# A change to a kernel

A Trainium2 kernel in Tile for eight cores. Each change is traced through the code before it is run; then its result is given, and at the end why.

## The inputs

From the reference program:

~~~python
D_MODEL = 2048
BATCH = 1
SEQ = 512
DEPTH = 1
N_META = 16
W_A = D_MODEL
H_A = 16
HD_A = W_A // H_A
CONV_A = 4
LRU_C = 8.0
W_B = D_MODEL
CONV_B = 31
EPS = 1e-6
SPLIT_SIZES = (W_A, W_A, W_B, W_B, W_B, D_MODEL, D_MODEL)
N_IN = sum(SPLIT_SIZES)
SPLIT_IDX = tuple(int(v) for v in np.cumsum(SPLIT_SIZES)[:-1])
kernel_name = "hybrid_rglru_conformer_conv_block"
_drawn_inputs = setup_float32
def setup_float32(seed: int = 0) -> dict:
    key = jax.random.key(0)
    ks = jax.random.split(key, 24)
    f32 = jnp.float32
    nrm = lambda k, shape, s: (jax.random.normal(k, shape, f32) * s).astype(f32)
    x = jax.random.normal(ks[0], (BATCH, SEQ, D_MODEL), f32)
    meta = nrm(ks[1], (N_META, D_MODEL), 1.0)
    norm_g = 1.0 + nrm(ks[2], (DEPTH, D_MODEL), 0.05)
    w_in = nrm(ks[3], (DEPTH, D_MODEL, N_IN), D_MODEL ** -0.5)
    conv_a_w = nrm(ks[4], (DEPTH, CONV_A, W_A), CONV_A ** -0.5)
    conv_a_b = nrm(ks[5], (DEPTH, W_A), 0.02)
    w_rg = nrm(ks[6], (DEPTH, H_A, HD_A, HD_A), HD_A ** -0.5)
    b_rg = nrm(ks[7], (DEPTH, W_A), 0.02)
    w_ig = nrm(ks[8], (DEPTH, H_A, HD_A, HD_A), HD_A ** -0.5)
    b_ig = nrm(ks[9], (DEPTH, W_A), 0.02)
    a_c = jax.random.uniform(ks[10], (DEPTH, W_A), f32, 0.9, 0.999)
    s = a_c ** (1.0 / LRU_C)
    lru_lambda = jnp.log(s) - jnp.log1p(-s)
    conv_b_w = nrm(ks[11], (DEPTH, CONV_B, W_B), CONV_B ** -0.5)
    conv_b_b = nrm(ks[12], (DEPTH, W_B), 0.02)
    ln_b_g = 1.0 + nrm(ks[13], (DEPTH, W_B), 0.05)
    ln_b_b = nrm(ks[14], (DEPTH, W_B), 0.02)
    w_proj_a = nrm(ks[15], (DEPTH, W_A, D_MODEL), W_A ** -0.5)
    w_proj_b = nrm(ks[16], (DEPTH, W_B, D_MODEL), W_B ** -0.5)
    w_out = nrm(ks[17], (DEPTH, D_MODEL, D_MODEL), D_MODEL ** -0.5)
    final_g = 1.0 + nrm(ks[18], (D_MODEL,), 0.05)
    return {"x": x, "meta": meta, "norm_g": norm_g, "w_in": w_in,
            "conv_a_w": conv_a_w, "conv_a_b": conv_a_b, "w_rg": w_rg, "b_rg": b_rg,
            "w_ig": w_ig, "b_ig": b_ig, "lru_lambda": lru_lambda,
            "conv_b_w": conv_b_w, "conv_b_b": conv_b_b, "ln_b_g": ln_b_g, "ln_b_b": ln_b_b,
            "w_proj_a": w_proj_a, "w_proj_b": w_proj_b, "w_out": w_out, "final_g": final_g}
def setup_float32(seed=0):
    import zlib
    import numpy as np
    out = dict(_drawn_inputs(seed))
    spreads = {}
    factors = {'norm_g': 2.763,
     'b_rg': 32.829,
     'b_ig': 26.697,
     'conv_b_b': 8.0,
     'ln_b_g': 4.932,
     'ln_b_b': 8.0}
    for name, (base, spread) in spreads.items():
        noise = np.random.default_rng([zlib.crc32(name.encode()), seed]).standard_normal(out[name].shape)
        drawn = base * np.exp(spread * noise) if base else spread * noise
        out[name] = __import__('jax').numpy.asarray(drawn.astype(out[name].dtype))
    for name, factor in factors.items():
        out[name] = (out[name] * factor).astype(out[name].dtype)
    return out
def setup_inputs():
    return {k: jnp.asarray(v).astype(jnp.bfloat16) for k, v in setup_float32(0).items()}
~~~

## The kernel

This version passes the check below.

~~~python
import concourse.bass as bass
from concourse import mybir
from concourse.masks import make_identity
BF = mybir.dt.bfloat16
F32 = mybir.dt.float32
ACTF = mybir.ActivationFunctionType
ALU = mybir.AluOpType
SH = ("core_a", "core_b", "hbm")
EPS = 1e-6
def input_shard_spec():
    last2 = (None, SH)
    last3 = (None, None, SH)
    return {
        "x": (None, SH, None), "meta": (SH, None),
        "conv_a_w": last3, "conv_a_b": last2, "b_rg": last2, "b_ig": last2,
        "lru_lambda": last2, "conv_b_w": last3, "conv_b_b": last2,
        "ln_b_g": last2, "ln_b_b": last2,
        "w_rg": (None, SH, None, None), "w_ig": (None, SH, None, None),
        "w_proj_a": last3, "w_proj_b": last3, "w_out": last3,
        "final_g": (SH,),
    }
def kernel(tc, ins, outs):
    nc = tc.nc
    E = mybir.EngineType
    out = outs[0][0]
    x = ins["x"][0]
    w_in = ins["w_in"][0].rearrange("(k p) n -> p k n", p=128)
    pid = nc.sync.partition_id()
    mult, add, sub, amax = ALU.mult, ALU.add, ALU.subtract, ALU.max
    V, A, T = nc.vector, nc.scalar, nc.tensor
    scr_p = nc.dram_tensor("scr_p", [256, 544], BF).ap()
    scr_x = nc.dram_tensor("scr_x", [8, 64, 256], BF).ap()
    a2a_x = nc.dram_tensor("a2a_x", [512, 256], BF).ap()
    scr_y = nc.dram_tensor("scr_y", [2, 128], F32).ap()
    I32 = mybir.dt.int32
    NR = 4
    ND = 31 - 4 * NR
    with tc.sbuf_pool(name="sb", bufs=1) as sb, tc.sbuf_pool(name="wp", bufs=5) as wp, \
            tc.sbuf_pool(name="tmp", bufs=2) as tmp, tc.sbuf_pool(name="slot", bufs=7) as slot, \
            tc.psum_pool(name="ps", bufs=8) as pp:
        def bank(shape, dt=F32):
            return pp.tile(shape, dt, name="b")
        def sl16(rows=128, cols=2048):
            return slot.tile([128, 2160], BF, name="s")[0:rows, 0:cols]
        def sl32(n):
            return slot.tile([128, 2160], BF, name="s")[:].bitcast(F32)[:, 0:2 * n].rearrange("p (i t) -> p i t", i=2)
        g_rstd = sb.tile([128, 8, 66], F32, name="g_rstd")
        KP = [(0, 2), (2, 4), (4, 8), (8, 12), (12, 16)]
        g_x = [sb.tile([128, 8, 66 * (b - a)], BF, name=f"g_x{a}") for a, b in KP]
        g_st = sb.tile([128, 8, 8], F32, name="g_st")
        g_ya = [sb.tile([128, 8, 512], BF, name=f"g_ya{c}") for c in range(2)]
        g_yb = [sb.tile([128, 8, 512], BF, name=f"g_yb{c}") for c in range(2)]
        g_m = [sb.tile([128, 8, 256], BF, name=f"g_m{c}") for c in range(3)]
        g_m3 = [sb.tile([128, 8, 128], BF, name=f"g_m3{i}") for i in range(2)]
        g_f = [sb.tile([128, 8, 129], F32, name=f"g_f{c}") for c in range(3)]
        g_f3 = [sb.tile([128, 8, 128], BF, name=f"g_f3{i}") for i in range(2)]
        g_s3 = sb.tile([128, 8, 2], F32, name="g_s3")
        dsts = [g_rstd, g_st, g_s3] + g_x + g_ya + g_yb + g_m + g_m3 + g_f + g_f3
        xown = sl16(66)
        gq = sb.tile([16, 128], BF, name="gq")
        prm = sb.tile([11 + ND, 256], BF, name="prm")
        wrg = sb.tile([128, 2, 128], BF, name="wrg")
        wig = sb.tile([128, 2, 128], BF, name="wig")
        fg = sb.tile([128, 256], BF, name="fg")
        def wpart(t, s, k0, k1):
            nc.sync.dma_start(out=t[:, k0:k1, :], in_=w_in[:, k0:k1, bass.ds(pid * 256 + 2048 * s, 256)])
        wt = {}
        def wnew(n):
            wt[n] = wp.tile([128, 16, 256], BF, name="w")
            return wt[n]
        def wproj(n, src):
            nc.sync.dma_start(out=wnew(n)[:], in_=ins[src][0].rearrange("(k p) n -> p k n", p=128))
        with tc.collective(replica_groups=[list(range(8))], shared_outs=[t[:] for t in dsts] + [a2a_x], sems=23) as cc, \
                tc.manual_schedule(engines={E.PE, E.DVE, E.Activation, E.Pool, E.SP}):
            nsem = [0]
            def gather(dst, src):
                i = nsem[0]
                nsem[0] += 1
                inc = cc.remote_dma_broadcast_einops(dst[:], src, remote_sem=cc.sems[i],
                                                     repeat="R p f -> S p R f")
                cc.wait_inc(cc.sems[i], inc, acquire=[dst[:]])
            nc.sync.dma_start(out=xown[0:64, 0:512], in_=x[:, 0:512])
            A.dma_start(out=gq[:], in_=ins["norm_g"][0].rearrange("(k p) -> k p", p=128))
            A.dma_start(out=xown[64:66, :], in_=ins["meta"][:, :])
            A.dma_start(out=xown[0:64, 512:2048], in_=x[:, 512:2048])
            vecs = ["conv_a_b", "b_rg", "b_ig", "lru_lambda", "conv_b_b", "ln_b_g", "ln_b_b"]
            def vec(eng, j):
                eng.dma_start(out=prm[4 + j:5 + j, :], in_=ins[vecs[j]][:, :])
            A.dma_start(out=prm[0:4, :], in_=ins["conv_a_w"][0])
            A.dma_start(out=prm[11:11 + ND, :], in_=ins["conv_b_w"][0, 4 * NR:31, :])
            w = wnew("gb")
            for q in range(2):
                wpart(w, 3, 4 * q, 4 * q + 4)
            wz = tmp.tile([128, 512], BF, name="zz")
            V.memset(wz[:], 0.0)
            ident = sb.tile([128, 128], BF, name="ident")
            make_identity(nc, ident[:])
            onesf = sb.tile([66, 128], F32, name="onesf")
            V.memset(onesf[:], 1.0)
            onec = sb.tile([128, 1], BF, name="onec")
            V.memset(onec[:], 1.0)
            epsc = sb.tile([128, 1], F32, name="epsc")
            V.memset(epsc[:], EPS)
            identf = sb.tile([66, 66], F32, name="identf")
            V.tensor_copy(identf[:], ident[0:66, 0:66])
            E4 = sb.tile([128, 32], BF, name="E4")
            for j in range(4):
                V.tensor_copy(E4[32 * j:32 * j + 32, :], ident[32 * j:32 * j + 32, 32 * j:32 * j + 32])
            A.preload_act_table(ACTF.Sqrt)
            p = sb.tile([128, 2, 544], BF, name="p")
            xaz = sb.tile([128, 2, 531], BF, name="xaz")
            nc.gpsimd.memset(p[:, :, 0:14], 0.0)
            nc.gpsimd.memset(p[:, :, 542:544], 0.0)
            nc.gpsimd.memset(xaz[:, :, 0:3], 0.0)
            for j in range(4):
                vec(nc.gpsimd, j)
            warm = bank([128, 512])
            for _ in range(7):
                T.matmul(warm[:], wz[:, 0:128], wz[:], start=True, stop=True)
            gT = sb.tile([128, 16], BF, name="gT")
            send = sl16(128, 1056).rearrange("p (k t) -> p k t", k=16)
            gps = bank([128, 16], BF)
            T.transpose(gps[:], gq[:], ident[0:16, 0:16])
            V.tensor_copy(gT[:], gps[:])
            for q, (k0, k1) in enumerate(KP):
                n = k1 - k0
                tp = bank([128, n, 66], BF)
                for d in range(n):
                    T.transpose(tp[:, d, :], xown[:, 128 * (k0 + d):128 * (k0 + d) + 128], ident[0:66, 0:66])
                V.tensor_tensor(send[:, k0:k1, :], tp[:],
                                gT[:, k0:k1].unsqueeze(2).broadcast_to([128, n, 66]), mult)
                gather(g_x[q], send[:, k0:k1, :].rearrange("p k t -> p (k t)"))
                if q in (1, 4):
                    nc.sync.dma_start(out=scr_y[0:1, 0:33].bitcast(BF), in_=send[0:1, k0, :])
                if q == 1:
                    wpart(w, 3, 8, 12)
                    wpart(w, 3, 12, 16)
            wpart(wnew("vb"), 2, 0, 8)
            wpart(wt["vb"], 2, 8, 16)
            for n, sx in (("xa", 0), ("sa", 1)):
                wpart(wnew(n), sx, 0, 16)
            for _ in range(11):
                T.matmul(warm[:, 0:256], wz[:, 0:128], wz[:, 0:256], start=True, stop=True)
            ss = sb.tile([66, 1], F32, name="ss")
            rs0 = sb.tile([66, 1], F32, name="rs0")
            rs1 = sb.tile([66, 1], F32, name="rs1")
            diag = sb.tile([66, 66], F32, name="diag")
            rown = sb.tile([128, 66], F32, name="rown")
            A.activation(sl16(66), xown, ACTF.Square, accum_out=ss[:])
            A.activation(rs0[:], ss[:], ACTF.Sqrt, bias=epsc[0:66, :], scale=1.0 / 2048)
            for j in range(4, 7):
                vec(A, j)
            V.reciprocal(rs1[:], rs0[:])
            V.tensor_scalar(diag[:], identf[:], rs1[:], None, mult)
            def gx(k):
                q = [j for j in range(5) if KP[j][0] <= k < KP[j][1]][0]
                return g_x[q], 66 * (k - KP[q][0])
            def hx(k, h):
                t, o = gx(k)
                return t[:, 4 * h:4 * h + 4, o:o + 66]
            def hfull(k):
                t, o = gx(k)
                return t[:, :, o:o + 64]
            pr = sb.tile([128, 2, 11 + ND], F32, name="pr")
            lam = pr[:, :, 7]
            sp4 = sb.tile([128, 2], F32, name="sp4")
            sp4n = sb.tile([128, 2], F32, name="sp4n")
            ab = sb.tile([128, 2], F32, name="ab")
            mx = sb.tile([128, 2], F32, name="mx")
            hb = sb.tile([128, 2, 2], F32, name="hb")
            def params():
                prps = bank([128, 2, 32], BF)
                for i in range(2):
                    T.transpose(prps[:, i, 0:11 + ND], prm[:, 128 * i:128 * i + 128], ident[0:11 + ND, 0:11 + ND])
                V.tensor_copy(pr[:], prps[:, :, 0:11 + ND])
                V.tensor_scalar(mx[:], lam, -1.0, 0.0, mult, amax)
                V.scalar_tensor_tensor(ab[:], lam, -1.0, lam, mult, amax)
                A.activation(ab[:], ab[:], ACTF.Exp, scale=-1.0)
                A.activation(ab[:], ab[:], ACTF.Ln, bias=1.0)
                V.tensor_tensor(sp4[:], ab[:], mx[:], add)
                V.tensor_scalar(sp4[:], sp4[:], 4.0, None, mult)
                V.tensor_scalar(sp4n[:], sp4[:], -1.0, None, mult)
                V.tensor_scalar(hb[:], pr[:, :, 5:7], 0.5, None, mult)
                V.tensor_scalar(pr[:, :, 11:11 + ND], pr[:, :, 11:11 + ND], 0.5, None, mult)
            gps4 = [[bank([128, 264]) for _ in range(2)] for _ in range(2)]
            for q, (k0, k1) in enumerate(KP):
                for i in range(2):
                    for h in range(2):
                        for k in range(k0, k1):
                            T.matmul(gps4[i][h][:], wt["gb"][:, k, 128 * i:128 * i + 128], hx(k, h),
                                     start=(k == 0), stop=(k == 15))
                if q == 3:
                    params()
                if q == 1:
                    rps = bank([128, 66])
                    T.matmul(rps[:], onesf[:], diag[:], start=True, stop=True)
                    V.tensor_copy(rown[:], rps[:])
                    gather(g_rstd, rown[:])
            nc.gpsimd.dma_start(out=wrg[:], in_=ins["w_rg"][0].rearrange("h i j -> i h j"))
            nc.gpsimd.dma_start(out=wig[:], in_=ins["w_ig"][0].rearrange("h i j -> i h j"))
            cw = sl16(8).rearrange("s (j n) -> s j n", j=4)[:, :, 0:256]
            V.memset(cw, 0.0)
            nc.gpsimd.dma_start(out=cw[0:7, :, :], in_=ins["conv_b_w"][0, 0:28, :].rearrange("(s j) n -> s j n", j=4))
            nc.gpsimd.dma_start(out=cw[7:8, 0:3, :], in_=ins["conv_b_w"][:, 28:31, :])
            nc.gpsimd.dma_start(out=fg[:], in_=ins["final_g"][:].partition_broadcast(128))
            cwq = sl16(8, 1024).rearrange("s (q j c) -> s q j c", q=8, j=4)
            nc.gpsimd.tensor_copy(cwq.rearrange("s q j c -> s j q c"), cw.rearrange("s j (q c) -> s j q c", c=32))
            def zfull(name, i):
                r = []
                for h in range(2):
                    ps = bank([128, 264])
                    for k in range(16):
                        T.matmul(ps[:], wt[name][:, k, 128 * i:128 * i + 128],
                                 hx(k, h), start=(k == 0), stop=(k == 15))
                    r.append(ps)
                return r
            def zmm(name, i, mid=None):
                ps = bank([128, 512])
                for k in range(16):
                    T.matmul(ps[:], wt[name][:, k, 128 * i:128 * i + 128],
                             hfull(k), start=(k == 0), stop=(k == 15))
                    if k == 7 and mid:
                        mid()
                return ps
            def evac(pss, dst):
                for h in range(2):
                    v = pss[h][:].rearrange("p (r t) -> p r t", r=4)
                    rs = g_rstd[:, 4 * h:4 * h + 4, :]
                    V.tensor_tensor(dst[:, 16 + 256 * h:272 + 256 * h].rearrange("p (r t) -> p r t", r=4),
                                    v[:, :, 0:64], rs[:, :, 0:64], mult)
                    V.tensor_tensor(dst[:, 8 * h:8 * h + 8].rearrange("p (r t) -> p r t", r=4),
                                    v[:, :, 64:66], rs[:, :, 64:66], mult)
            def evacp(pss, dst):
                for h in range(2):
                    V.tensor_tensor(dst[:, 264 * h:264 * h + 264], pss[h][:],
                                    g_rstd[:, 4 * h:4 * h + 4, :].rearrange("p r t -> p (r t)"), mult)
            def xmul(dst, ps):
                V.tensor_tensor(dst.rearrange("p (r t) -> p r t", r=8), ps[:].rearrange("p (r t) -> p r t", r=8),
                                g_rstd[:, :, 0:64], mult)
            tg = sl32(528)
            def gbpost(i):
                evacp(gps4[i], tg[:, i, :])
                A.activation(tg[:, i, :], tg[:, i, :], ACTF.Tanh, scale=0.5)
            gbpost(0)
            gbpost(1)
            vz = sl16(128, 1056).rearrange("p (i t) -> p i t", i=2)
            x4 = [None, None]
            def vbpost(vps, i):
                evacp(vps, vz[:, i, :])
                tv, vv = (t[:, i, :].rearrange("p (r t) -> p r t", r=8) for t in (tg, vz))
                V.scalar_tensor_tensor(p[:, i, 30:542].rearrange("p (r t) -> p r t", r=8), tv[:, :, 0:64], 1.0,
                                       vv[:, :, 0:64], add, mult)
                V.scalar_tensor_tensor(p[:, i, 14:30].rearrange("p (r t) -> p r t", r=8), tv[:, :, 64:66], 1.0,
                                       vv[:, :, 64:66], add, mult)
                nc.sync.dma_start(out=scr_p[128 * i:128 * i + 128, :], in_=p[:, i, :])
                x4[i] = sl16(128, 2160).rearrange("p (g t) -> p g t", g=4)
                for j in range(4):
                    nc.sync.dma_start(out=x4[i][32 * j:32 * j + 32, :, :],
                                in_=scr_p[128 * i:128 * i + 128, :].rearrange("(g c) t -> c g t", c=32)[:, :, j:j + 540])
            cacc = sb.tile([128, 2, 512], F32, name="cacc")
            def dtap(i, k):
                src = p[:, i, 4 * NR + k:4 * NR + k + 512]
                if k == 0:
                    A.activation(cacc[:, i, :], src, ACTF.Identity, bias=pr[:, i, 8:9], scale=pr[:, i, 11:12])
                else:
                    V.scalar_tensor_tensor(cacc[:, i, :], src, pr[:, i, 11 + k:12 + k], cacc[:, i, :], mult, add)
            vbpost(zfull("vb", 0), 0)
            dtap(0, 0)
            nc.sync.dma_start(out=scr_x.rearrange("s t f -> t s f"), in_=x.rearrange("t (s f) -> t s f", s=8))
            vps1 = zfull("vb", 1)
            early = min(5, ND)
            for k in range(1, early):
                dtap(0, k)
            wtps = bank([128, 8, 8], BF)
            for q in range(8):
                T.transpose(wtps[:, q, :], cwq[:, q, :, :].rearrange("s j c -> s (j c)"), ident[0:8, 0:8])
            wtab = sb.tile([128, 8 * NR], BF, name="wtab")
            lhsW = sb.tile([128, 8 * NR, 32], BF, name="lhsW")
            vbpost(vps1, 1)
            dtap(1, 0)
            V.tensor_scalar(wtab[:].rearrange("p (q s) -> p q s", q=8), wtps[:, :, 0:NR], 0.5, None, mult)
            nc.gpsimd.tensor_tensor(lhsW[:], E4[:].unsqueeze(1).broadcast_to([128, 8 * NR, 32]),
                                    wtab[:].unsqueeze(2).broadcast_to([128, 8 * NR, 32]), mult)
            for n, sx in (("sb", 4), ("ma", 5), ("mb", 6)):
                wpart(wnew(n), sx, 0, 16)
            yc = sb.tile([128, 2, 512], BF, name="yc")
            ysq = sb.tile([128, 2, 512], BF, name="ysq")
            order = []
            late = [(0, k) for k in range(early, ND)]
            for k in range(1, ND):
                order.append((1, k))
                if late:
                    order.append(late.pop(0))
            def dtaps(n):
                for _ in range(min(n, len(order))):
                    dtap(*order.pop(0))
            xc = sb.tile([128, 2, 528], BF, name="xc")
            accs = sl32(528)
            prod = sl32(528)
            def conva(xps, i):
                evac(xps, xaz[:, i, 3:531])
                A.activation(accs[:, i, :], xaz[:, i, 0:528], ACTF.Identity, bias=pr[:, i, 4:5], scale=pr[:, i, 0:1])
                for k in range(1, 4):
                    A.activation(prod[:, k % 2, :], xaz[:, i, k:k + 528], ACTF.Copy, scale=pr[:, i, k:k + 1])
                    nc.gpsimd.tensor_tensor(xc[:, i, :] if k == 3 else accs[:, i, :], accs[:, i, :],
                                            prod[:, k % 2, :], add)
            xps0 = zfull("xa", 0)
            dtaps(2)
            conva(xps0, 0)
            dtaps(7)
            conva(zfull("xa", 1), 1)
            dtaps(8)
            i = nsem[0]
            nsem[0] += 1
            inc = cc.remote_dma_broadcast_einops(a2a_x.flatten(), scr_x.flatten(), remote_sem=cc.sems[i],
                                                 rearrange="R (S c) -> S (R c)")
            cc.wait_inc(cc.sems[i], inc, acquire=[a2a_x])
            tr = sl32(528)
            ti = sl32(528)
            aa = sl32(528)
            wproj("pa", "w_proj_a")
            xres = sb.tile([128, 4, 256], BF, name="xres")
            cps = [bank([128, 512]) for _ in range(2)]
            for i in range(2):
                for s in range(NR):
                    for g in range(4):
                        q = 4 * i + g
                        T.matmul(cps[i][32 * g:32 * g + 32, :], lhsW[:, NR * q + s, :],
                                 x4[i][:, g, 4 * s:4 * s + 512], start=(s == 0), stop=(s == NR - 1),
                                 tile_position=(0, 32 * g))
            a2 = sl32(528)
            th = tr
            def gate_pre(ps):
                zz = tmp.tile([128, 512], BF, name="zz")
                t1 = tmp.tile([128, 512], F32, name="t1")
                xmul(zz[:], ps)
                A.activation(t1[:], zz[:], ACTF.Tanh, scale=0.5)
                return zz, t1
            def gate_post(r, i, zt):
                V.scalar_tensor_tensor(r[:, i, :], zt[1][:], 1.0, zt[0][:], add, mult)
            sa2 = sb.tile([128, 2, 512], BF, name="sa2")
            sb2 = sb.tile([128, 2, 512], BF, name="sb2")
            sa0 = zmm("sa", 0)
            for i in range(2):
                for (wg, dst, bi) in ((wrg, tr, 0), (wig, ti, 1)):
                    for h in range(2):
                        ps = bank([128, 264])
                        T.matmul(ps[:], wg[:, i, :], xc[:, i, 264 * h:264 * h + 264], start=True, stop=True)
                        A.activation(dst[:, i, 264 * h:264 * h + 264], ps[:], ACTF.Tanh,
                                     bias=hb[:, i, bi:bi + 1], scale=0.5)
            def lru1(i):
                A.activation(aa[:, i, :], tr[:, i, :], ACTF.Exp, bias=sp4n[:, i:i + 1], scale=sp4n[:, i:i + 1])
                A.activation(th[:, i, :], tr[:, i, :], ACTF.Tanh, bias=sp4[:, i:i + 1], scale=sp4[:, i:i + 1])
                A.activation(a2[:, i, :], aa[:, i, :], ACTF.Square)
                A.activation(th[:, i, :], th[:, i, :], ACTF.Relu)
                A.activation(a2[:, i, :], a2[:, i, :], ACTF.Identity, bias=1.0)
                A.activation(ti[:, i, :], ti[:, i, :], ACTF.Identity, bias=1.0)
                nc.gpsimd.tensor_tensor(a2[:, i, :], a2[:, i, :], th[:, i, :], mult)
                nc.gpsimd.tensor_tensor(ti[:, i, :], ti[:, i, :], xc[:, i, :], mult)
            zsa = [gate_pre(sa0)]
            dtaps(8)
            lru1(0)
            zsa.append(gate_pre(zmm("sa", 1)))
            wproj("pb", "w_proj_b")
            nc.sync.dma_start(out=xres[:], in_=a2a_x.rearrange("(c t) e -> t c e", t=128))
            lru1(1)
            for i in range(2):
                while any(t[0] == i for t in order):
                    dtaps(1)
                V.tensor_tensor(yc[:, i, :], cps[i][:], cacc[:, i, :], add)
                A.activation(ysq[:, i, :], yc[:, i, :], ACTF.Square)
            st = sb.tile([128, 8], F32, name="st")
            sps = bank([128, 4, 2])
            def lnstats():
                for c in range(4):
                    for j, src in enumerate((yc, ysq)):
                        for i in range(2):
                            T.matmul(sps[:, c, j:j + 1], src[:, i, 128 * c:128 * c + 128], onec[:],
                                     start=(i == 0), stop=(i == 1))
            sb0ps = zmm("sb", 0)
            sb1ps = zmm("sb", 1, lnstats)
            V.tensor_copy(st[:], sps[:].rearrange("p c j -> p (c j)"))
            gather(g_st, st[:])
            for i in range(2):
                gate_post(sa2, i, zsa[i])
            for i in range(2):
                A.activation(a2[:, i, :], a2[:, i, :], ACTF.Sqrt)
            A.preload_act_table(ACTF.Tanh)
            zsb = [gate_pre(sb0ps), gate_pre(sb1ps)]
            hh = sl32(528)
            for i in range(2):
                nc.gpsimd.tensor_tensor(ti[:, i, :], ti[:, i, :], a2[:, i, :], mult)
            sst = sb.tile([128, 8], F32, name="sst")
            mv = sb.tile([128, 4, 2], F32, name="mv")
            var = sb.tile([128, 4], F32, name="var")
            t4 = sb.tile([128, 4], F32, name="t4")
            rsm = sb.tile([128, 8], F32, name="rsm")
            rhi = sb.tile([128, 8], BF, name="rhi")
            rlo = sb.tile([128, 8], BF, name="rlo")
            V.tensor_reduce(sst[:], g_st[:].rearrange("p r f -> p f r"), mybir.AxisListType.X, add)
            V.tensor_scalar(mv[:].rearrange("p c j -> p (c j)"), sst[:], 1.0 / 2048, None, mult)
            mean, ex2 = mv[:, :, 0], mv[:, :, 1]
            V.tensor_tensor(var[:], mean, mean, mult)
            V.tensor_tensor(var[:], ex2, var[:], sub)
            V.tensor_scalar(var[:], var[:], 0.0, EPS, amax, add)
            y = rsm[:, 0:4]
            V.tensor_scalar(t4[:].bitcast(I32), var[:].bitcast(I32), 1, None, ALU.logical_shift_right)
            V.tensor_scalar(y.bitcast(I32), t4[:].bitcast(I32), -1, 0x5F3759DF, mult, add)
            for _ in range(2):
                V.scalar_tensor_tensor(t4[:], y, -0.5, y, mult, mult)
                V.tensor_tensor(t4[:], t4[:], var[:], mult)
                V.scalar_tensor_tensor(y, t4[:], 1.5, y, add, mult)
            V.tensor_tensor(rsm[:, 4:8], mean, y, mult)
            V.tensor_copy(rhi[:], rsm[:])
            V.tensor_tensor(rlo[:], rsm[:], rhi[:], sub)
            ya = sb.tile([128, 2, 2, 256], BF, name="ya")
            def yout(h):
                sl = slice(256 * h, 256 * h + 256)
                V.scalar_tensor_tensor(ya[:, h, :, :], hh[:, :, 16 + 256 * h:272 + 256 * h], 0.25,
                                       sa2[:, :, sl], mult, mult)
                gather(g_ya[h], ya[:, h, :, :].rearrange("p i t -> p (i t)"))
            for i in range(2):
                V.tensor_tensor_scan(hh[:, i, :], aa[:, i, :], ti[:, i, :], 0.0, mult, add)
            yout(0)
            rb = [bank([128, 512]) for _ in range(2)]
            def rbcast():
                for j in range(2):
                    for c in range(4):
                        for n, r in enumerate((rhi, rlo)):
                            T.matmul(rb[j][:, 128 * c:128 * c + 128],
                                     r[:, 4 * j + c:4 * j + c + 1].broadcast_to([128, 128]), ident[:],
                                     start=(n == 0), stop=(n == 1))
            tma = sl32(512)
            tmb = sl32(512)
            def mgate(t, i, ps):
                xmul(t[:, i, :], ps)
                A.activation(t[:, i, :], t[:, i, :], ACTF.Tanh, scale=0.5)
            ma0 = zmm("ma", 0)
            rbcast()
            ma1 = zmm("ma", 1)
            yb = sb.tile([128, 2, 2, 256], BF, name="yb")
            def lnout(h, between=None):
                v = tmp.tile([128, 2, 256], F32, name="v")
                tv = tmp.tile([128, 512], F32, name="t1")[:].rearrange("p (i t) -> p i t", i=2)
                sl = slice(256 * h, 256 * h + 256)
                V.tensor_tensor(v[:], yc[:, :, sl], rb[0][:, sl].unsqueeze(1).broadcast_to([128, 2, 256]), mult)
                V.tensor_tensor(v[:], v[:], rb[1][:, sl].unsqueeze(1).broadcast_to([128, 2, 256]), sub)
                if between:
                    between()
                for i in range(2):
                    A.activation(v[:, i, :], v[:, i, :], ACTF.Identity, bias=pr[:, i, 10:11], scale=pr[:, i, 9:10])
                A.activation(tv, v[:], ACTF.Tanh, scale=0.5)
                V.scalar_tensor_tensor(v[:], tv, 1.0, v[:], add, mult)
                V.scalar_tensor_tensor(yb[:, h, :, :], v[:], 0.25, sb2[:, :, sl], mult, mult)
                gather(g_yb[h], yb[:, h, :, :].rearrange("p i t -> p (i t)"))
            def silu_sb():
                for i in range(2):
                    gate_post(sb2, i, zsb[i])
            wproj("wo", "w_out")
            lnout(0, silu_sb)
            mgate(tma, 0, ma0)
            mgate(tma, 1, ma1)
            yout(1)
            mb0 = zmm("mb", 0)
            lnout(1)
            mgate(tmb, 0, mb0)
            mgate(tmb, 1, zmm("mb", 1))
            A.preload_act_table(ACTF.Sqrt)
            m1 = sl32(512)
            def PY(n, c, i):
                g = (g_ya, g_yb)[n == "pb"]
                hs = slice(128 * (c % 2), 128 * (c % 2) + 128)
                gy = g[c // 2][:].rearrange("p r (i t) -> p (r i) t", i=2)
                il = (0, 1) if i is None else (i,)
                ps = bank([128, len(il), 128])
                for j, ii in enumerate(il):
                    for k in range(16):
                        T.matmul(ps[:, j, :], wt[n][:, k, 128 * ii:128 * ii + 128], gy[:, k, hs],
                                 start=(k == 0), stop=(k == 15))
                return ps, slice(il[0], il[-1] + 1), slice(128 * c, 128 * c + 128)
            def PA(c):
                ps, il, sl = PY("pa", c, None)
                V.scalar_tensor_tensor(m1[:, il, sl], tma[:, il, sl], 1.0, ps[:], add, mult)
            def PB(c, i, dst):
                ps, il, sl = PY("pb", c, i)
                mm = tmp.tile([128, 2, 128], BF, name="mm")
                V.scalar_tensor_tensor(tmb[:, il, sl], tmb[:, il, sl], 1.0, ps[:], add, mult)
                V.tensor_tensor(mm[:, il, :], m1[:, il, sl], tmb[:, il, sl], add)
                gather(dst, mm[:, il, :].rearrange("p i t -> p (i t)"))
            def W(c):
                gm = g_m[c][:].rearrange("p r (i t) -> p (r i) t", i=2)
                ps = bank([128, 256])
                for k in range(16):
                    T.matmul(ps[:], gm[:, k, :], wt["wo"][:, k, :], start=(k == 0), stop=(k == 15))
                h = tmp.tile([128, 256], F32, name="h")
                V.scalar_tensor_tensor(h[:], ps[:], 0.5, xres[:, c, :], mult, add)
                pk = tmp.tile([128, 129], F32, name="pk")
                V.tensor_tensor(pk[:, 0:128].bitcast(BF), h[:], fg[:], mult)
                jk = tmp.tile([128, 256], BF, name="jk")
                A.activation(jk[:], h[:], ACTF.Square, accum_out=pk[:, 128:129])
                gather(g_f[c], pk[:])
            def F(c):
                fs = tmp.tile([128, 1], F32, name="fs")
                V.tensor_reduce(fs[:], g_f[c][:, :, 128:129].rearrange("p r o -> p (r o)"),
                                mybir.AxisListType.X, add)
                A.activation(fs[:], fs[:], ACTF.Sqrt, bias=epsc[:], scale=1.0 / 2048)
                V.reciprocal(fs[:], fs[:])
                o = sl16().rearrange("p (r f) -> p r f", r=8)
                for q in range(2):
                    rs = slice(4 * q, 4 * q + 4)
                    V.tensor_scalar(o[:, rs, :], g_f[c][:, rs, 0:128].bitcast(BF), fs[:], None, mult)
                    nc.sync.dma_start(out=out[128 * c:128 * c + 128, 1024 * q:1024 * q + 1024],
                                      in_=o[:, rs, :].rearrange("p r f -> p (r f)"))
            def W3():
                ss3 = tmp.tile([128, 2], F32, name="ss3")
                hs = tmp.tile([128, 256], F32, name="h")
                pk = tmp.tile([128, 2, 128], BF, name="pk3")
                jk = tmp.tile([128, 256], BF, name="jk")
                for e in range(2):
                    cs = slice(128 * e, 128 * e + 128)
                    ps = bank([128, 128])
                    for i in range(2):
                        for r in range(8):
                            T.matmul(ps[:], g_m3[i][:, r, :], wt["wo"][:, 2 * r + i, cs],
                                     start=(i == 0 and r == 0), stop=(i == 1 and r == 7))
                    V.scalar_tensor_tensor(hs[:, cs], ps[:], 0.5, xres[:, 3, cs], mult, add)
                    A.activation(jk[:, cs], hs[:, cs], ACTF.Square, accum_out=ss3[:, e:e + 1])
                    V.tensor_tensor(pk[:, e, :], hs[:, cs], fg[:, cs], mult)
                    if e == 1:
                        gather(g_s3, ss3[:])
                    gather(g_f3[e], pk[:, e, :])
            def F3():
                fs = tmp.tile([128, 1], F32, name="fs")
                V.tensor_reduce(fs[:], g_s3[:].rearrange("p r o -> p (r o)"), mybir.AxisListType.X, add)
                A.activation(fs[:], fs[:], ACTF.Sqrt, bias=epsc[:], scale=1.0 / 2048)
                V.reciprocal(fs[:], fs[:])
                o = sl16().rearrange("p (r e f) -> p r e f", r=8, e=2)
                V.tensor_scalar(o[:, :, 0, :], g_f3[0][:], fs[:], None, mult)
                for q, eng in ((0, nc.sync), (1, A)):
                    rs = slice(4 * q, 4 * q + 4)
                    V.tensor_scalar(o[:, rs, 1, :], g_f3[1][:, rs, :], fs[:], None, mult)
                    eng.dma_start(out=out[384:512, 1024 * q:1024 * q + 1024], in_=o[:, rs, :, :].rearrange("p r e f -> p (r e f)"))
            PA(0)
            PB(0, None, g_m[0])
            PA(1)
            PB(1, None, g_m[1])
            W(0)
            PA(2)
            F(0)
            W(1)
            PB(2, None, g_m[2])
            F(1)
            PA(3)
            for i in range(2):
                PB(3, i, g_m3[i])
            W(2)
            W3()
            F(2)
            F3()
~~~

## The check

Each version is built for the chip and then run in the instruction-level simulator with its race detector on. The run must end, and the outputs must be finite and agree with the reference within bounds. A version can fail by a data race, a semaphore race, a deadlock, NaN or inf, wrong values, a read of memory that it has not written, or a refusal by the build. The simulator fills memory that was never written with NaN and refuses most reads of bytes that still belong to an earlier tile. Tile gives a tile its slot at its first write; tiles of one tag take their slots in the order in which the code first writes them, while other ready work may be reordered; a deadlock over slots is found when the kernel is built.

## Change 1, to the kernel above

~~~diff
--- before.py
+++ after.py
@@ -168,6 +168,7 @@
             ab = sb.tile([128, 2], F32, name="ab")
             mx = sb.tile([128, 2], F32, name="mx")
             hb = sb.tile([128, 2, 2], F32, name="hb")
+            lnh = sb.tile([128, 2, 2], F32, name="lnh")
             def params():
                 prps = bank([128, 2, 32], BF)
                 for i in range(2):
@@ -181,6 +182,7 @@
                 V.tensor_scalar(sp4[:], sp4[:], 4.0, None, mult)
                 V.tensor_scalar(sp4n[:], sp4[:], -1.0, None, mult)
                 V.tensor_scalar(hb[:], pr[:, :, 5:7], 0.5, None, mult)
+                V.tensor_scalar(lnh[:], pr[:, :, 9:11], 0.5, None, mult)
                 V.tensor_scalar(pr[:, :, 11:11 + ND], pr[:, :, 11:11 + ND], 0.5, None, mult)
             gps4 = [[bank([128, 264]) for _ in range(2)] for _ in range(2)]
             for q, (k0, k1) in enumerate(KP):
@@ -271,16 +273,10 @@
             early = min(5, ND)
             for k in range(1, early):
                 dtap(0, k)
-            wtps = bank([128, 8, 8], BF)
-            for q in range(8):
-                T.transpose(wtps[:, q, :], cwq[:, q, :, :].rearrange("s j c -> s (j c)"), ident[0:8, 0:8])
             wtab = sb.tile([128, 8 * NR], BF, name="wtab")
             lhsW = sb.tile([128, 8 * NR, 32], BF, name="lhsW")
             vbpost(vps1, 1)
             dtap(1, 0)
-            V.tensor_scalar(wtab[:].rearrange("p (q s) -> p q s", q=8), wtps[:, :, 0:NR], 0.5, None, mult)
-            nc.gpsimd.tensor_tensor(lhsW[:], E4[:].unsqueeze(1).broadcast_to([128, 8 * NR, 32]),
-                                    wtab[:].unsqueeze(2).broadcast_to([128, 8 * NR, 32]), mult)
             for n, sx in (("sb", 4), ("ma", 5), ("mb", 6)):
                 wpart(wnew(n), sx, 0, 16)
             yc = sb.tile([128, 2, 512], BF, name="yc")
@@ -305,6 +301,12 @@
                     nc.gpsimd.tensor_tensor(xc[:, i, :] if k == 3 else accs[:, i, :], accs[:, i, :],
                                             prod[:, k % 2, :], add)
             xps0 = zfull("xa", 0)
+            wtps = bank([128, 8, 8], BF)
+            for q in range(8):
+                T.transpose(wtps[:, q, :], cwq[:, q, :, :].rearrange("s j c -> s (j c)"), ident[0:8, 0:8])
+            V.tensor_scalar(wtab[:].rearrange("p (q s) -> p q s", q=8), wtps[:, :, 0:NR], 0.5, None, mult)
+            nc.gpsimd.tensor_tensor(lhsW[:], E4[:].unsqueeze(1).broadcast_to([128, 8 * NR, 32]),
+                                    wtab[:].unsqueeze(2).broadcast_to([128, 8 * NR, 32]), mult)
             dtaps(2)
             conva(xps0, 0)
             dtaps(7)
@@ -341,13 +343,14 @@
             sa2 = sb.tile([128, 2, 512], BF, name="sa2")
             sb2 = sb.tile([128, 2, 512], BF, name="sb2")
             sa0 = zmm("sa", 0)
-            for i in range(2):
+            def gates(i):
                 for (wg, dst, bi) in ((wrg, tr, 0), (wig, ti, 1)):
                     for h in range(2):
                         ps = bank([128, 264])
                         T.matmul(ps[:], wg[:, i, :], xc[:, i, 264 * h:264 * h + 264], start=True, stop=True)
                         A.activation(dst[:, i, 264 * h:264 * h + 264], ps[:], ACTF.Tanh,
                                      bias=hb[:, i, bi:bi + 1], scale=0.5)
+            gates(0)
             def lru1(i):
                 A.activation(aa[:, i, :], tr[:, i, :], ACTF.Exp, bias=sp4n[:, i:i + 1], scale=sp4n[:, i:i + 1])
                 A.activation(th[:, i, :], tr[:, i, :], ACTF.Tanh, bias=sp4[:, i:i + 1], scale=sp4[:, i:i + 1])
@@ -360,7 +363,8 @@
             zsa = [gate_pre(sa0)]
             dtaps(8)
             lru1(0)
-            zsa.append(gate_pre(zmm("sa", 1)))
+            sa1 = zmm("sa", 1, lambda: gates(1))
+            zsa.append(gate_pre(sa1))
             wproj("pb", "w_proj_b")
             nc.sync.dma_start(out=xres[:], in_=a2a_x.rearrange("(c t) e -> t c e", t=128))
             lru1(1)
@@ -377,16 +381,16 @@
                         for i in range(2):
                             T.matmul(sps[:, c, j:j + 1], src[:, i, 128 * c:128 * c + 128], onec[:],
                                      start=(i == 0), stop=(i == 1))
+            for i in range(2):
+                gate_post(sa2, i, zsa[i])
             sb0ps = zmm("sb", 0)
             sb1ps = zmm("sb", 1, lnstats)
             V.tensor_copy(st[:], sps[:].rearrange("p c j -> p (c j)"))
             gather(g_st, st[:])
-            for i in range(2):
-                gate_post(sa2, i, zsa[i])
+            zsb = [gate_pre(sb0ps)]
             for i in range(2):
                 A.activation(a2[:, i, :], a2[:, i, :], ACTF.Sqrt)
             A.preload_act_table(ACTF.Tanh)
-            zsb = [gate_pre(sb0ps), gate_pre(sb1ps)]
             hh = sl32(528)
             for i in range(2):
                 nc.gpsimd.tensor_tensor(ti[:, i, :], ti[:, i, :], a2[:, i, :], mult)
@@ -422,6 +426,7 @@
             for i in range(2):
                 V.tensor_tensor_scan(hh[:, i, :], aa[:, i, :], ti[:, i, :], 0.0, mult, add)
             yout(0)
+            zsb.append(gate_pre(sb1ps))
             rb = [bank([128, 512]) for _ in range(2)]
             def rbcast():
                 for j in range(2):
@@ -443,13 +448,14 @@
                 v = tmp.tile([128, 2, 256], F32, name="v")
                 tv = tmp.tile([128, 512], F32, name="t1")[:].rearrange("p (i t) -> p i t", i=2)
                 sl = slice(256 * h, 256 * h + 256)
-                V.tensor_tensor(v[:], yc[:, :, sl], rb[0][:, sl].unsqueeze(1).broadcast_to([128, 2, 256]), mult)
-                V.tensor_tensor(v[:], v[:], rb[1][:, sl].unsqueeze(1).broadcast_to([128, 2, 256]), sub)
+                for i in range(2):
+                    V.tensor_tensor(v[:, i, :], yc[:, i, sl], rb[0][:, sl], mult)
+                for i in range(2):
+                    V.tensor_tensor(v[:, i, :], v[:, i, :], rb[1][:, sl], sub)
+                    A.activation(tv[:, i, :], v[:, i, :], ACTF.Tanh, bias=lnh[:, i, 1:2], scale=lnh[:, i, 0:1])
+                    A.activation(v[:, i, :], v[:, i, :], ACTF.Identity, bias=pr[:, i, 10:11], scale=pr[:, i, 9:10])
                 if between:
                     between()
-                for i in range(2):
-                    A.activation(v[:, i, :], v[:, i, :], ACTF.Identity, bias=pr[:, i, 10:11], scale=pr[:, i, 9:10])
-                A.activation(tv, v[:], ACTF.Tanh, scale=0.5)
                 V.scalar_tensor_tensor(v[:], tv, 1.0, v[:], add, mult)
                 V.scalar_tensor_tensor(yb[:, h, :, :], v[:], 0.25, sb2[:, :, sl], mult, mult)
                 gather(g_yb[h], yb[:, h, :, :].rearrange("p i t -> p (i t)"))
@@ -499,16 +505,22 @@
                 jk = tmp.tile([128, 256], BF, name="jk")
                 A.activation(jk[:], h[:], ACTF.Square, accum_out=pk[:, 128:129])
                 gather(g_f[c], pk[:])
-            def F(c):
+            def scale_of(src):
                 fs = tmp.tile([128, 1], F32, name="fs")
-                V.tensor_reduce(fs[:], g_f[c][:, :, 128:129].rearrange("p r o -> p (r o)"),
-                                mybir.AxisListType.X, add)
+                V.tensor_reduce(fs[:], src.rearrange("p r o -> p (r o)"), mybir.AxisListType.X, add)
                 A.activation(fs[:], fs[:], ACTF.Sqrt, bias=epsc[:], scale=1.0 / 2048)
                 V.reciprocal(fs[:], fs[:])
+                return fs
+            def F(c):
+                fs = scale_of(g_f[c][:, :, 128:129])
                 o = sl16().rearrange("p (r f) -> p r f", r=8)
                 for q in range(2):
                     rs = slice(4 * q, 4 * q + 4)
-                    V.tensor_scalar(o[:, rs, :], g_f[c][:, rs, 0:128].bitcast(BF), fs[:], None, mult)
+                    if c == 2 and q == 1:
+                        for r in range(4, 8):
+                            A.activation(o[:, r, :], g_f[c][:, r, 0:128].bitcast(BF), ACTF.Copy, scale=fs[:])
+                    else:
+                        V.tensor_scalar(o[:, rs, :], g_f[c][:, rs, 0:128].bitcast(BF), fs[:], None, mult)
                     nc.sync.dma_start(out=out[128 * c:128 * c + 128, 1024 * q:1024 * q + 1024],
                                       in_=o[:, rs, :].rearrange("p r f -> p (r f)"))
             def W3():
@@ -530,15 +542,12 @@
                         gather(g_s3, ss3[:])
                     gather(g_f3[e], pk[:, e, :])
             def F3():
-                fs = tmp.tile([128, 1], F32, name="fs")
-                V.tensor_reduce(fs[:], g_s3[:].rearrange("p r o -> p (r o)"), mybir.AxisListType.X, add)
-                A.activation(fs[:], fs[:], ACTF.Sqrt, bias=epsc[:], scale=1.0 / 2048)
-                V.reciprocal(fs[:], fs[:])
+                fs = scale_of(g_s3[:])
                 o = sl16().rearrange("p (r e f) -> p r e f", r=8, e=2)
-                V.tensor_scalar(o[:, :, 0, :], g_f3[0][:], fs[:], None, mult)
                 for q, eng in ((0, nc.sync), (1, A)):
                     rs = slice(4 * q, 4 * q + 4)
-                    V.tensor_scalar(o[:, rs, 1, :], g_f3[1][:, rs, :], fs[:], None, mult)
+                    for e in range(2):
+                        V.tensor_scalar(o[:, rs, e, :], g_f3[e][:, rs, :], fs[:], None, mult)
                     eng.dma_start(out=out[384:512, 1024 * q:1024 * q + 1024], in_=o[:, rs, :, :].rearrange("p r e f -> p (r e f)"))
             PA(0)
             PB(0, None, g_m[0])
~~~

### Trace

1. Hunks in order.
- `lnh` [128,2,2] F32 is new in `sb`, written in `params()`.
- The `wtps` bank, `wtab` and `lhsW` writes move after `zfull("xa", 0)`; `cwq` (tag `s`) lives longer.
- `gates(i)` splits the gate matmuls; `gates(1)` runs inside `zmm("sa", 1)` at k==7, using four tag `b` banks.
- `gate_post(sa2, ...)` moves before `sb0ps`.
- `gate_pre(sb0ps)` comes before the two Sqrt calls; `gate_pre(sb1ps)` after `yout(0)` (tags `zz`, `t1`).
- `lnout` splits by i, takes Tanh from `lnh`, and writes `tv` (tag `t1`) and `v` before `between()`.
- `F`/`F3` share `scale_of`; `F(2)` puts its second half on ScalarE; `F3` splits its first write.

2. `lnh`. `vec` puts vector j on row 4+j, so `pr` column 9 is `ln_b_g` and 10 is `ln_b_b`. The write `lnh = pr[:, :, 9:11]*0.5` follows `V.tensor_copy(pr[:], ...)`. The new Tanh computes tanh(0.5·g·v + 0.5·b), equal to the old tanh(0.5·(g·v+b)). Bias and scale are [128,1] F32 pointers, legal for ACTIVATE. It adds 16 bytes of data. The pools sum to about 204,600 bytes, against roughly 212,990 usable, so space holds.

3. The `wtps` move. PE now runs the xa0 matmuls, eight transposes, then xa1. DVE runs `vbpost(vps1, 1)`, `wtab`, two taps, `evac`. Does xa0 need a bank that DVE frees only after `wtab`? Live then are vps1 (2), xps0 (2) and wtps (1); the four `gps4` banks are emptied in `gbpost`, earlier on DVE. Five of eight: no cycle. `lhsW` is written on Pool before `conva`'s Pool adds and read by the `cps` matmuls later in the code, so the first read follows its writer.

4. `cwq` lives longer. Tag `s` in first-write order: xown, send, the Square junk, cw, cwq, tg, vz, x4[0], x4[1], accs, prod. When x4[1] is written, xown and send are free. accs and prod find two more slots free, since the last uses of the junk and cw are earlier. After the transposes cwq frees, and with tg and vz gives three slots for tr, ti, aa: 7 of 7 with x4[0], x4[1], accs, prod. a2 needs one more in `lru1(0)`; accs and prod had their last readers in `conva(..., 1)`, before that. It fits.

5. `gates(1)` inside `zmm("sa", 1)`. Banks: cps 2, sa0 1, gates(0) 4, sa1 1 make eight; gates(1) needs four freed. Its predecessors are read by ScalarE Tanh calls in `gates(0)` and, for sa0, by `xmul`. Neither waits on gates(1). ScalarE order is gates(0), sa0 Tanh, lru1(0), gates(1), sa1 Tanh, lru1(1). PE finishes sa1 k=8..15 after the gate matmuls, and each group has its own bank, so `start=True` there cannot clear sa1's written bits: the Trainium skill's PSUM page confines that clear to the bank of the output.
`lru1(0)` overwrites only `th[:, 0, :]` of `tr`; gates(1) writes `tr[:, 1, :]` and `ti[:, 1, :]`, and `lru1(1)` comes later. Values are unchanged.

6. Tags `zz` and `t1`, two slots each. Order of `t1`: sa0, sa1, sb0, sb1, tv(0), tv(1); `zz` has wz first, then the same four gates. sb0 needs sa0's pair: `gate_post(sa2, 0, ...)` now precedes `gate_pre(sb0ps)` on DVE. sb1 needs sa1's, likewise read before. The `gate_post` pair itself waits only for Tanh calls before `lru1(1)`. Holding sb1ps longer adds one bank beside ma0, rb (2) and ma1: five.

7. tv(0) is the hard one. At its first write both `t1` slots belong to zsb[0] and zsb[1], whose last reads are in `between()` → `gate_post(sb2, ...)`, now later in the code than `A.activation(tv[:, i, :], v[:, i, :], ACTF.Tanh, ...)`. Before, `between()` came first. Is there a cycle? ScalarE stops at Tanh i=0 until a `t1` slot is free. DVE's list is mult 0, mult 1, sub 0, sub 1, gate_post 0, gate_post 1, then the `v` product that reads tv.
Does sub 1 depend on ScalarE? It reads `v[:, 1, :]` and `rb[1]` and writes `v[:, 1, :]`; ScalarE before it touches only `v[:, 0, :]`, disjoint bytes. gate_post 0 needs the sb0 Tanh, gate_post 1 the sb1 Tanh, both earlier in ScalarE's list.
So DVE reaches gate_post 0 without ScalarE, zsb[0] is released, tv(0) gets its slot, and Tanh proceeds. The first DVE instruction needing tv is after both gate_posts. There is no cycle in the engine graph.
Whether the builder can place DVE's later reads before ScalarE's earlier-written Tanh rests on slots being given at the first write while other ready work moves. Keeping each engine's own order is enough; a strict global order over engines would stall here. The printed lines do not show `manual_schedule`'s body.

8. tv(1): one slot is tv(0)'s, the other zsb[1]'s, freed in `silu_sb`. `lnout(1)` has no `between`. Free.

9. `lnout` in place. For each i, Tanh reads `v[:, i, :]` before Identity overwrites it, both on ScalarE, written in that order. The final `scalar_tensor_tensor` reads both tv halves and v. Each DVE instruction has one PSUM input, `rb[j]`.

10. Sqrt and Tanh. `gate_pre(sb0ps)` comes before Sqrt; the preload afterwards serves sb1. `a2` is complete from `lru1`, and its Pool multiply stays after Sqrt.

11. `F(2)`, q=1: r=4..7, input `g_f[2][:, r, 0:128]` viewed as 256 bf16, output `o[:, r, :]` of 256; Copy with a pointer scale is the form used for `prod`. The DMA of `o[:, 4:8, :]` follows. `F3` for rs 0:4 and 4:8, e=0,1 writes all 16 blocks, each before its DMA. `scale_of(g_s3[:])` sums 16 values; for F it sums eight.

12. Gathers keep their order: g_x 5, rstd, a2a, g_st, ya/yb 4, g_m 3, g_m3 2, g_f 3, s3, f3 2 = 23, matching `sems=23`.

13. Forecast: no numeric fault or unordered access appears. The riskiest new access is tv(0)'s first write with both `t1` slots held; the disjoint `v[:, i, :]` halves and the `between()` position ahead of the first DVE read of tv close it, given per-engine order. A build-time slot deadlock is the remaining alternative. A pass is expected.

Verdict before the run: it passes the check (chance of passing: 66 in 100).

### Result

The version passed the check.

## Why change 1 passed

A near version deadlocked:

~~~text
concourse.bass_interp.DeadlockException: Deadlock detected!
Tile zz_765 (needed by I-767, InstTensorTensor from kernel.py::240) is waiting for a slot of tag 'zz' (without tag= or offset=, a tile's tag is its name) of pool 'tmp' (bufs=2); all of that tag's slots are held by zz_679, zz_727.
If the tiles on a line above must be live at the same time, raise bufs= for their tag or give some of them another tag.
Core 0, ins I-768, InstActivation from kernel.py::339 deadlocked waiting for instruction I-767, InstTensorTensor from kernel.py::240 to complete in instruction I-768
[cut]
~~~

From that version to this one:

~~~diff
--- before.py
+++ after.py
@@ -382,11 +382,11 @@
                             T.matmul(sps[:, c, j:j + 1], src[:, i, 128 * c:128 * c + 128], onec[:],
                                      start=(i == 0), stop=(i == 1))
+            for i in range(2):
+                gate_post(sa2, i, zsa[i])
             sb0ps = zmm("sb", 0)
-            zsb = [gate_pre(sb0ps)]
             sb1ps = zmm("sb", 1, lnstats)
             V.tensor_copy(st[:], sps[:].rearrange("p c j -> p (c j)"))
             gather(g_st, st[:])
-            for i in range(2):
-                gate_post(sa2, i, zsa[i])
+            zsb = [gate_pre(sb0ps)]
             for i in range(2):
                 A.activation(a2[:, i, :], a2[:, i, :], ACTF.Sqrt)
~~~

The tightest place is the pair of slots of `zz` (and of `t1`) in `tmp`, `bufs=2`. `zsa` holds both from `gate_pre(sa0)` and `gate_pre(sa1)` until `gate_post(sa2, i, zsa[i])` reads them. `gate_pre(sb0ps)` first-writes one more `zz` tile with `xmul`, on VectorE, the engine that also runs `gate_post`.

In the near version `zsb = [gate_pre(sb0ps)]` stood ahead of the `gate_post` loop. The message fits: `zz_765`, needed by the TensorTensor I-767, waits while `zz_679` and `zz_727` hold the tag. I-768, an InstActivation, waits for I-767. The message names no source tile, but its numbers fit a count of tiles and instructions along the code: `zz_679` and `zz_727` are the `sa0` and `sa1` tiles, `zz_765` is the `sb0` one, and I-768 is the Tanh in `gate_pre`. The readers that would free the slots come later in VectorE's code order, so nothing frees them.

Here the loop precedes `sb0ps` and `zsb = [gate_pre(sb0ps)]` follows it, so both slots are free. The original kernel was protected by the same order: its loop stood before `zsb = [gate_pre(sb0ps), gate_pre(sb1ps)]`.

The deciding rule, stated by the message: a tile waits for a slot of its tag while all are held. The engine order comes from the code.

The trace in hindsight. Step 6 decided it: "`gate_post(sa2, 0, ...)` now precedes `gate_pre(sb0ps)` on DVE". That is the order the near version lacked.

Step 9 is false in "Each DVE instruction has one PSUM input": in `lnout` the mults and subs read `rb`, but the two `scalar_tensor_tensor` calls read no PSUM. Step 9 also says that the final `scalar_tensor_tensor` reads `tv` and `v`; the first of the two does, and the final one reads `v` and `sb2`. Neither slip changes anything.

Recounts hold: 23 gathers, eight banks in step 5, five in step 6, seven `s` slots, 16 bytes for `lnh`.

Step 7 rested on the unprinted body of `manual_schedule`. The pass settles that `tv`'s first write, now ahead of `between()` in the code, causes no slot deadlock at the build; a chip was not run.

To carry over. When a gate's first write moves in a kernel with hand-kept engine order, count its tag's slots and, if older tiles hold them all, check that the reads freeing one do not wait for that write: any on that same engine have to come earlier.
